# Transformer block: delta-rule mixer, differential attention, two-choice mixture of experts, LayerNorm

A Trainium2 kernel in Tile, and a series of changes to it. Each change is traced through the code, then its result is given.

The kernel runs 512 tokens of width 1024 as four row tiles of 128 tokens, with most large products done as three matmuls over high and low halves of the operands (`mm3`). Tiles of tags "B" and "M" share 19 and 17 slots (7 for "M" in the later pool), and matmul results pass through three "G" and five "T" banks before ScalarE and VectorE evacuate them. After the mixer and attention, `route` turns each token's two expert choices into slot indices; rows are gathered per expert from `h1d`, and experts 0 to 13 are scattered with addition into the DRAM tile `acc`. Experts 14 and 15 stay on chip in `to_row` and `ykeep`, and `finish` adds them by matmul to the rows of `acc`, normalises and stores. Semaphores are derived from the recorded accesses, while `strict`, `fenced` and `behind` add program-order edges; `beyond` handles experts with more than 128 tokens and then repeats `finish`.

## The inputs

The reference program's inputs, by name, type and shape:

~~~text
x: float32 [1, 512, 1024]
p: float32 [1, 1, 512, 256]
emb_ln_g: float32 [1024]
emb_ln_b: float32 [1024]
w_in: float32 [1, 1024, 5640]
b_in: float32 [1, 5640]
conv_w: float32 [1, 4, 1536]
dn_a_log: float32 [1, 4]
dn_dt_bias: float32 [1, 4]
dn_norm_w: float32 [1, 128]
w_dn_o: float32 [1, 512, 1024]
da_lq1: float32 [1, 64]
da_lk1: float32 [1, 64]
da_lq2: float32 [1, 64]
da_lk2: float32 [1, 64]
da_subln_w: float32 [1, 128]
w_da_o: float32 [1, 512, 1024]
w_out: float32 [1, 1024, 1024]
ln1_g: float32 [1, 1024]
ln1_b: float32 [1, 1024]
w_router_group: float32 [1, 1024, 4]
b_router_group: float32 [1, 4]
w_router_expert: float32 [1, 1024, 16]
b_router_expert: float32 [1, 16]
w_exp_gate: float32 [1, 16, 1024, 256]
w_exp_up: float32 [1, 16, 1024, 256]
w_exp_down: float32 [1, 16, 256, 1024]
w_ple_gate: float32 [1, 1024, 1024]
b_ple_gate: float32 [1, 1024]
w_ple_proj: float32 [1, 256, 1024]
ln2_g: float32 [1, 1024]
ln2_b: float32 [1, 1024]
~~~

## The kernel

This version passes the check below. Parts that the changes do not touch are left out, as marked.

~~~python
import math
from contextlib import ExitStack, contextmanager
import concourse.bass as bass
import concourse.tile as tile
from concourse import mybir
from concourse._compat import with_exitstack
F32 = mybir.dt.float32
F32R = mybir.dt.float32r
BF16 = mybir.dt.bfloat16
I32 = mybir.dt.int32
AF = mybir.ActivationFunctionType
OP = mybir.AluOpType
AX = mybir.AxisListType
PSUM = bass.MemoryType.PSUM
DRAM = bass.MemoryType.DRAM
S = 512
D = 1024
NT = 4
NE = 16
ALPHA = 2.0 ** 0.25
LN_EPS = 1e-5
RMS_EPS = 1e-6
LAM_INIT = 0.8 - 0.6 * math.exp(-0.3 * 0)
BIG = 1e30
PGW = (262, 262, 262, 258)
PW = 504
C_EMBG, C_EMBB, C_BIN, C_CONV, C_DNW, C_SUB = 0, 8, 16, 56, 104, 105
NCOL = 106
R_ALOG, R_DT, R_LQ, R_LK = 0, 4, 8, 136
R_BB, R_BPG = 264, 784
R_EG, R_EB, R_G1, R_B1, R_G2, R_B2 = 1828, 2852, 3876, 4900, 5924, 6948
NROW = 7972
K_ID, K_U, K_ONE, K_CAP, K_M1, K_M2, K_IOTA, K_PID = 0, 128, 256, 384, 512, 576, 640, 768
K_DESC = 773
K_DIST = 780
NCST = 780 + 512
NKEEP = 780
NB, NM, NM2, NX, NY = 19, 17, 7, 3, 2
IFE, ALLL = 15, 0
KEEPR = 0
PREPAT = 0
POOLS = []
DEEP, FIRST = 2, 0
LOADS, SPLITS, PGL, AHEAD = 9, 4, 8, 3
def steps(gen):
    for _ in gen:
        pass
def weave(main, side, per):
    n = 0
    live = True
    for _ in main:
        n += 1
        if live and n % per == 0:
            live = next(side, None) is not None
    for _ in side:
        pass
@with_exitstack
def block_kernel(ctx, tc, x, pT, wA, wB, wO, wM, wPG, wPP, wE, wD, cols, rows, consts, out):
    nc = tc.nc
    PE, DVE, ACT, POOL = nc.tensor, nc.vector, nc.scalar, nc.gpsimd
    cp = ctx.enter_context(tc.tile_pool(name="cp", bufs=1))
    bp = ctx.enter_context(tc.tile_pool(name="bp", bufs=NB))
    sp = ctx.enter_context(tc.tile_pool(name="sp", bufs=3))
    mps = ExitStack()
    mp = mps.enter_context(tc.tile_pool(name="mp", bufs=NM))
    pg = ctx.enter_context(tc.tile_pool(name="pg", bufs=3, space=PSUM))
    pt = ctx.enter_context(tc.tile_pool(name="pt", bufs=5, space=PSUM))
    dp = ctx.enter_context(tc.tile_pool(name="dp", bufs=1, space=DRAM))
    n_tiles = [0]
    mids = [mp]
    def nm(base):
        n_tiles[0] += 1
        return f"{base}_{n_tiles[0]}"
    def big(shape, dt=F32, name="big"):
        return bp.tile([128] + list(shape), dt, name=nm(name), tag="B")
    def mid(shape, dt=F32, name="mid"):
        return mids[-1].tile([128] + list(shape), dt, name=nm(name), tag="M")
    def small(w, dt=F32, name="small"):
        return cp.tile([128, w], dt, name=nm(name))
    def tiny(w, name, dt=F32):
        return sp.tile([128, w], dt, name=name, tag="tiny4")
    def bank(name="ps"):
        return pt.tile([128, 512], F32, name=nm(name), tag="T")
    def gbank(name="pg"):
        return pg.tile([128, 512], F32, name=nm(name), tag="G")
    def h4(ap):
        return ap.rearrange("p (h d) -> p h d", h=4)
    def bc(ap2, n):
        return ap2.rearrange("p (h o) -> p h o", o=1).to_broadcast([128, 4, n])
    def row_ap(off, n):
        return bass.AP(tensor=rows.tensor, offset=rows.offset + off, ap=[[0, 128], [1, n]])
    @contextmanager
    def strict(*engines):
        traced = nc.cur_bb.bb.instructions
        n0 = len(traced)
        yield
        for eng in engines:
            mine = [i for i in traced[n0:] if i.engine == eng.engine]
            for a_, b_ in zip(mine, mine[1:]):
                tc.add_manual_dep(b_, a_.name, mybir.DependencyInfo(mybir.DependencyClass.NoSync, mybir.DependencyReason.DATA),
                                  reason="program order")
    @contextmanager
    def fenced(*engines):
        traced = nc.cur_bb.bb.instructions
        n0 = len(traced)
        last = {eng: next(i for i in reversed(traced) if i.engine == eng.engine) for eng in engines}
        yield
        for eng in engines:
            for i in traced[n0:]:
                if i.engine == eng.engine:
                    tc.add_manual_dep(i, last[eng].name, mybir.DependencyInfo(mybir.DependencyClass.NoSync, mybir.DependencyReason.DATA),
                                      reason="behind")
    def behind(eng):
        return tc.issue_after(next(i for i in reversed(nc.cur_bb.bb.instructions) if i.engine == eng.engine))
    NWARM = 12
# ... lines 116 to 120 left out
    cst = cp.tile([128, NKEEP], F32, name="cst")
# ... lines 122 to 124 left out
    def load_x(t):
        nc.sync.dma_start(xt[t // 2][:, t % 2, :], x[t * 128:(t + 1) * 128, :])
    def load_c0():
        nc.sync.dma_start(cst[:, 0:K_CAP], consts[:, 0:K_CAP])
    er, sel = mid([512], name="er")[:4], mid([512], name="sel")[:4]
    eh, el_, sr = (mid([512], F32R, name="es")[:4] for _ in range(3))
    EC = "AAAA"
    def split_emb():
        ACT.activation(eh, er, AF.Copy)
        DVE.tensor_copy(sr, sel)
        DVE.tensor_tensor(el_, er, eh.bitcast(F32), op=OP.subtract)
    def spread_emb(i):
        ps = bank("pse")
        sl = slice((i % 2) * 512, (i % 2 + 1) * 512)
        for j, part in enumerate((eh, el_)):
            PE.matmul(ps, sr[:, i * 128:(i + 1) * 128], part, start=j == 0, stop=j == 1)
        if EC[i] == "A":
            ACT.activation(emb[:, i // 2, sl], ps, AF.Copy)
        else:
            DVE.tensor_copy(emb[:, i // 2, sl], ps)
    col = cp.tile([128, NCOL], F32, name="col")
# ... lines 146 to 153 left out
    half = cp.tile([128, 32], F32, name="half")
    POOL.memset(half[:, :16], -0.5)
    POOL.memset(half[:, 16:], 0.5)
    junk = cp.tile([128, 128], F32, name="junk")
    def pool_pow(out_ap, in_ap, n, neg=True):
        e = half[:, 0:n] if neg else half[:, 16:16 + n]
        POOL.tensor_tensor(out_ap, in_ap, e, op=OP.pow)
# ... lines 161 to 183 left out
    loads = []
    def flat(ap, nd):
        return ap if nd == 2 else ap.rearrange("p a b -> p (a b)")
    def load_to(n):
        while nload[0] < min(n, len(stream)):
# ... lines 189 to 197 left out
            if i >= where["E", (FIRST, 0)]:
                tc.add_manual_dep(loads[i], loads[i - DEEP].name,
                                  mybir.DependencyInfo(mybir.DependencyClass.Sync, mybir.DependencyReason.DATA), reason="few loads in flight")
            nload[0] += 1
    def split_to(n, lo_eng=DVE):
        while nsplit[0] < min(n, 2 * len(stream)):
# ... lines 204 to 214 left out
            nsplit[0] += 1
    def weights(kind, idx, loads=3, splits=2):
        n = where[kind, idx]
        n2 = stream[n][3][0] // 2
        load_to(n + 1 + loads)
        def get(k, sl=slice(None)):
            j, kk = divmod(k, n2)
            split_to(2 * n + j + 1 + splits)
            hl = parts[n, j]
            return hl[:, 0, kk, sl], hl[:, 1, kk, sl]
        return get
    def mm3(ps, n, term):
        for i in range(n):
            (lh, ll), (rh, rl) = term(i)
            PE.matmul(ps, lh, rh, start=i == 0, stop=False)
            PE.matmul(ps, lh, rl, start=False, stop=False)
            PE.matmul(ps, ll, rh, start=False, stop=i == n - 1)
            yield 1
    for ch in "prw01c32":
# ... lines 234 to 238 left out
        elif ch == "p":
            nc.sync.dma_start(ptile, pT)
        elif ch == "w":
            load_to(1)
        else:
            load_x(int(ch))
    load_to(3)
    nc.sync.dma_start(col, cols)
    nc.sync.dma_start(cst[:, K_CAP:], consts[:, K_CAP:NKEEP])
    rw = small(R_LQ, name="rw")
    nc.sync.dma_start(rw, row_ap(0, R_LQ))
    bb = [mid([260], name="bb") for _ in range(2)]
    for i in range(2):
        nc.sync.dma_start(bb[i], row_ap(R_BB + 260 * i, 260))
    ppd = dp.tile([S, D], F32, name="ppd")
    pth = big([2, 512], F32R, name="pth")
    ptl = big([2, 512], F32R, name="ptl")
    def split_p(eng):
        ACT.activation(pth, ptile, AF.Copy)
        eng.tensor_tensor(ptl, ptile, pth.bitcast(F32), op=OP.subtract)
    def ple_proj():
        w = weights("PP", 0, loads=2, splits=0)
        po = [big([2, 1024], name="PPo") for _ in range(2)]
        for t in range(NT):
            tq = slice(t * 128, (t + 1) * 128)
            for nh in range(2):
                ps = gbank()
                sl = slice(nh * 512, (nh + 1) * 512)
                yield from mm3(ps, 2, lambda k: ((pth[:, k, tq], ptl[:, k, tq]), w(k, sl)))
                ACT.activation(po[t // 2][:, t % 2, sl], ps, AF.Copy, scale=0.5 / ALPHA)
            nc.sync.dma_start(ppd[tq, :], po[t // 2][:, t % 2, :])
    hTh = [big([4, 512], F32R, name="hTh") for _ in range(2)]
    hTl = [big([4, 512], F32R, name="hTl") for _ in range(2)]
    h0d = dp.tile([S, D], F32, name="h0d")
    def row_stats(src, r, eps):
        st = sp.tile([128, 2, 6], F32, name="bnst")
        mv = sp.tile([128, 2], F32, name="bnmv", tag="tiny4")
        for i in range(2):
            DVE.bn_stats(st[:, i, :], src[:, i * 512:(i + 1) * 512])
        DVE.bn_aggr(mv, st)
        ve = tiny(1, "bnve")
        DVE.tensor_scalar(ve, mv[:, 1:2], eps, None, op0=OP.add)
        pool_pow(r, ve, 1)
        return mv[:, 0:1]
    rstd0 = small(4, name="rstd0")
    def affine(ht, mu, r, gb):
        DVE.scalar_tensor_tensor(ht, ht, mu, gb[:, 0, :], op0=OP.subtract, op1=OP.mult)
        DVE.scalar_tensor_tensor(ht, ht, r, gb[:, 1, :], op0=OP.mult, op1=OP.add)
    def norm_rows(ht, r, gb, eps=LN_EPS):
        affine(ht, row_stats(ht, r, eps), r, gb)
    def turn_rows(ht, hh, hl, tq):
        for kk in range(2):
            ps = bank("psh")
            for k in range(4):
                PE.transpose(ps[:, k * 128:(k + 1) * 128], ht[:, (kk * 4 + k) * 128:(kk * 4 + k + 1) * 128], ident)
            ACT.activation(hh[kk][:, :, tq], h4(ps), AF.Copy)
            DVE.tensor_tensor(hl[kk][:, :, tq], h4(ps), hh[kk][:, :, tq].bitcast(F32), op=OP.subtract)
    def x_rows(t):
        return xt[t // 2][:, t % 2, :]
    def stats0(t):
        return row_stats(x_rows(t), rstd0[:, t:t + 1], LN_EPS)
    def keep0(t):
        nc.sync.dma_start(h0d[t * 128:(t + 1) * 128, :], x_rows(t))
    def turn0(t):
        turn_rows(x_rows(t), hTh, hTl, slice(t * 128, (t + 1) * 128))
# ... lines 304 to 306 left out
    def cut0(t):
        return tuple(v[:, t:t + 1] for v in (nmu0, ss0, rstd0))
    def sums0(t):
        nmu, ss, rs = cut0(t)
        z = mus[t] = big([1024], name="z0")
        ACT.activation(z, x_rows(t), AF.Copy, accum_out=nmu)
        DVE.tensor_scalar(nmu, nmu, -1.0 / D, None, op0=OP.mult)
    def squares0(t):
        nmu, ss, rs = cut0(t)
        ACT.activation(mus[t], x_rows(t), AF.Square, bias=nmu, accum_out=ss)
        DVE.tensor_scalar(ss, ss, 1.0 / D, LN_EPS, op0=OP.mult, op1=OP.add)
        pool_pow(rs, ss, 1)
        DVE.tensor_tensor(nmu, nmu, rs, op=OP.mult)
    def bias0(t):
        nmu, _, rs = cut0(t)
        DVE.scalar_tensor_tensor(nmu, mus[t], -1.0, rs, op0=OP.mult, op1=OP.mult)
    def white0(t):
        nmu, _, rs = cut0(t)
        ACT.activation(x_rows(t), x_rows(t), AF.Identity, bias=nmu, scale=rs)
    def hk(k):
        return hTh[k // 4][:, k % 4, :], hTl[k // 4][:, k % 4, :]
    def cut(pair, tq):
        return pair[0][:, tq], pair[1][:, tq]
    ple = ple_proj()
    def ple_steps(n):
        for _ in range(n):
            next(ple, None)
    VB = big([4, 520], name="VB")
    def vda(c, t):
        w = weights("B", c)
        ps = gbank()
        tq = slice(t * 128, (t + 1) * 128)
        steps(mm3(ps[:, :260], 8, lambda k: (cut(hk(k), tq), w(k))))
        DVE.tensor_tensor(VB[:, t, c * 260:(c + 1) * 260], ps[:, :260], bb[c], op=OP.add)
# ... lines 341 to 371 left out
    HEAD = "E0 pP s2 e1 m0 e3 e2 e0 l1 l1 u1 l1 l1 l1 a0 l1 q1 l1 m3 l1 t0 w1 l1 l1 a3 l1 g1P s3 b1P s4 l99 t3 v00 t1 m2 v13 v11 a2 v01 l1 v03 t2 v10 v02 v12"
    with strict(PE, DVE, ACT, POOL):
        for k in HEAD.split():
            token(k)
    for t in range(NT):
        keep0(t)
    bw3, dnw, nbq, hb, ndum = (small(n, name="k") for n in (12, 2, 4, 16, 1))
    eal = small(4, name="eal")
    with behind(DVE):
        DVE.tensor_tensor(bw3, col[:, C_BIN:C_BIN + 12], col[:, C_CONV + 3:C_CONV + 48:4], op=OP.mult)
        DVE.tensor_scalar(dnw[:, 0:1], col[:, C_DNW:C_DNW + 1], 0.5, None, op0=OP.mult)
        DVE.tensor_scalar(dnw[:, 1:2], col[:, C_SUB:C_SUB + 1], 1.0 - LAM_INIT, None, op0=OP.mult)
        DVE.tensor_scalar(nbq, col[:, C_BIN + 16:C_BIN + 20], -0.125, None, op0=OP.mult)
        DVE.tensor_scalar(hb, col[:, C_BIN + 24:C_BIN + 40], 0.5, None, op0=OP.mult)
        DVE.tensor_scalar(ndum, dummy, -1.0, None, op0=OP.mult)
    with behind(ACT):
        ACT.activation(eal, rw[:, R_ALOG:R_ALOG + 4], AF.Exp)
    def proj(c, use):
        w = weights("A", c)
        for i in range(2):
            ps = gbank()
            yield from mm3(ps, 8, lambda k: (w(k, slice(i * 128, (i + 1) * 128)), hk(k)))
            use(2 * c + i, ps)
    def bcol(b):
        return col[:, C_BIN + b:C_BIN + b + 1]
    def conv_to(dst, b0):
        def use(b, ps):
            pad = mid([515], name="pad")
            POOL.memset(pad[:, 0:3], 0.0)
            w = [col[:, C_CONV + 4 * b + j:C_CONV + 4 * b + j + 1] for j in range(4)]
            ACT.activation(pad[:, 3:515], ps, AF.Identity, bias=bcol(b))
            acc = mid([512], name="acc")
            ACT.activation(acc, ps, AF.Identity, bias=bw3[:, b:b + 1], scale=w[3])
# ... lines 405 to 410 left out
    def projs(c0, use):
        yield from proj(c0, use)
        yield from proj(c0 + 1, use)
    KT = big([4, 512], name="KT")
    with fenced(DVE, ACT):
        steps(projs(0, conv_to(KT, 0)))
    b2 = cp.tile([128, 4, 4], F32, name="b2")
    ACT.activation(b2, VB[:, :, 256:260], AF.Tanh, scale=0.5)
    DVE.tensor_scalar(b2, b2, 1.0, 0.5, op0=OP.add, op1=OP.mult)
    ax = cp.tile([128, 4, 4], F32, name="ax")
    DVE.tensor_tensor(ax, VB[:, :, 516:520],
                      rw[:, R_DT:R_DT + 4].rearrange("p (o h) -> p o h", o=1).to_broadcast([128, 4, 4]), op=OP.add)
    aa = cp.tile([128, 4, 4], F32, name="aa")
# ... lines 424 to 427 left out
    gg = cp.tile([128, 4, 4], F32, name="gg")
# ... lines 429 to 435 left out
    PT = big([4, 4, 128], name="PT")
    AT = big([4, 4, 128], name="AT")
    X = big([4, 4, 128], name="X")
    T = big([4, 4, 128], name="T")
    KG = big([3, 4, 128], name="KG")
    PX = big([2, 32, 32], name="PX")
    PB, XB = PX[:64, 0], PX[:64, 1]
    PBd = dp.tile([4, 4, 4, 32, 32], F32, name="PBd")
    XBd = dp.tile([4, 4, 4, 32, 32], F32, name="XBd")
    def hcol(a, c, h):
        return a[:, c * 4 + h:c * 4 + h + 1]
    def prep_k():
# ... lines 448 to 474 left out
        for c in range(4):
# ... lines 476 to 480 left out
            E = AT[:, c]
# ... lines 482 to 489 left out
            P_ = PT[:, c]
# ... lines 491 to 500 left out
        TB = mid([256], name="TB")[:64]
# ... lines 502 to 515 left out
    QT = big([4, 512], name="QT")
    VT = big([4, 512], name="VT")
    def qv():
        yield from projs(2, conv_to(QT, 4))
        yield from projs(4, conv_to(VT, 8))
    weave(qv(), prep_k(), 1)
    ZG = big([4, 512], name="ZG")
    OR = big([4, 4, 128], name="OR")
    def zgate(b, ps):
        zb = mid([512], name="zb")
        ACT.activation(zb, ps, AF.Identity, bias=bcol(b))
        th = mid([512], name="zth")
        ACT.activation(th, zb, AF.Tanh, scale=0.5)
        DVE.scalar_tensor_tensor(ZG[:, b - 12, :], th, 1.0, zb, op0=OP.add, op1=OP.mult)
    KA = big([4, 512], name="KA")
    QA = big([4, 512], name="QA")
    def to_qa(b, ps):
        ACT.activation(QA[:, b - 16, :], ps, AF.Identity, bias=nbq[:, b - 16:b - 15], scale=-0.125)
    def to_ka(b, ps):
        ACT.activation(KA[:, b - 20, :], ps, AF.Identity, bias=bcol(b))
    def zqk():
        yield from proj(7, zgate)
        yield from projs(8, to_qa)
        yield from projs(10, to_ka)
    def inverse():
# ... lines 541 to 557 left out
        def ev(a):
            return a.rearrange("p h (n t s) -> p h n t s", n=2, t=2)[:, :, :, 0, :]
        def od(a):
            return a.rearrange("p h (n t s) -> p h n t s", n=2, t=2)[:, :, :, 1, :]
        def q4(a):
            return a.rearrange("p (h n s) -> p h n s", h=4, n=2)
        mk = cst[:, K_M1:K_M1 + 64].rearrange("p (o n s) -> p o n s", o=1, n=2).to_broadcast([128, 4, 2, 32])
        Zs = []
        for c in range(4):
# ... lines 567 to 569 left out
            Z = mid([4, 128], name="Z")
# ... lines 571 to 584 left out
        for c in range(4):
# ... lines 586 to 588 left out
            Z = mid([4, 64], name="Z2")
# ... lines 590 to 598 left out
    def scan():
        ST = None
        for c in range(4):
# ... lines 602 to 624 left out
            if c < 3:
# ... lines 626 to 628 left out
                SN = mid([4, 128], name="ST")
# ... lines 630 to 650 left out
            if c < 3:
                ST = SN
# ... lines 653 to 659 left out
    OHL = {}
    def split_o(c, po):
        tk = slice(c * 128, (c + 1) * 128)
        oh, ol = OHL[0]
        f = mid([4, 128], name="of")
        DVE.scalar_tensor_tensor(f, h4(po), dnw[:, 0:1], ZG[:, :, tk], op0=OP.mult, op1=OP.mult)
        ACT.activation(oh[:, :, tk], f, AF.Copy)
        DVE.tensor_tensor(ol[:, :, tk], f, oh[:, :, tk].bitcast(F32), op=OP.subtract)
    def dn_out():
        OHL[0] = (big([4, 512], F32R, name="OH"), big([4, 512], F32R, name="OL"))
        for c in range(4):
            po = bank("po")
            for h in range(4):
                PE.transpose(po[:, h * 128:(h + 1) * 128], OR[:, c, h, :], ident)
            split_o(c, po)
            yield 1
    def delta():
        yield from inverse()
        yield from scan()
        yield from dn_out()
# ... lines 680 to 691 left out
    AB = big([4, 512], name="AB")
# ... lines 693 to 695 left out
    LO, HI = slice(0, 64), slice(64, 128)
    def attention():
        OHL[1] = (big([4, 512], F32R, name="AH"), big([4, 512], F32R, name="AL"))
        st = {}
        def prep(h):
            q, k = QA[:, h, :], KA[:, h, :]
            for m, (own, other) in enumerate(((LO, HI), (HI, LO))):
                qs, ks, kl = (mid([512], F32R, name=n) for n in ("qs", "ks", "kl"))
                ACT.activation(qs[own], q[own], AF.Copy)
                DVE.tensor_tensor(qs[other], q[own], qs[own].bitcast(F32), op=OP.subtract)
                ACT.activation(ks[own], k[own], AF.Copy)
                POOL.tensor_copy(ks[other], ks[own])
                DVE.tensor_tensor(kl[own], k[own], ks[own].bitcast(F32), op=OP.subtract)
                POOL.tensor_copy(kl[other], kl[own])
                st["q", h, m], st["k", h, m], st["kl", h, m] = qs, ks, kl
            st["s0", h] = sp.tile([128, 4], F32, name="s0", tag="s0")
        def score(i):
            h, qt = divmod(i, 4)
            n = (qt + 1) * 128
            tq = slice(qt * 128, (qt + 1) * 128)
            s0 = st["s0", h]
            mn, s1, cc = tiny(2, "mn"), tiny(1, "s1"), tiny(1, "cc")
            P01 = []
            for m in range(2):
                qs, ks, kl = st["q", h, m], st["k", h, m], st["kl", h, m]
                ps = bank("psc")
                PE.matmul(ps[:, :n], qs[:, tq], ks[:, :n], start=True, stop=False)
                PE.matmul(ps[:, :n], qs[:, tq], kl[:, :n], start=False, stop=True)
                tt = mid([512], name="tt")
                DVE.tensor_tensor_reduce(tt[:, :n], ps[:, :n], AB[:, h, 512 - n:], scale=1.0, scalar=3.0e38, op0=OP.add,
                                         op1=OP.min, accum_out=mn[:, m:m + 1])
                ACT.activation(tt[:, :n], tt[:, :n], AF.Exp, bias=mn[:, m:m + 1], scale=-1.0,
                               accum_out=(s0[:, qt:qt + 1] if m == 0 else s1))
                P01.append(tt)
            DVE.reciprocal(cc, s1)
            DVE.tensor_scalar(cc, cc, s0[:, qt:qt + 1], nlam, op0=OP.mult, op1=OP.mult)
            DVE.scalar_tensor_tensor(P01[0][:, :n], P01[1][:, :n], cc, P01[0][:, :n], op0=OP.mult, op1=OP.add)
            st["a", i] = P01[0]
        def turn(i):
            qt = i % 4
            a = st.pop(("a", i))
            ps = bank("pat")
            for k in range(qt + 1):
                PE.transpose(ps[:, k * 128:(k + 1) * 128], a[:, k * 128:(k + 1) * 128], ident)
            aT = mid([512], name="aT")
            ACT.activation(aT[:, :(qt + 1) * 128], ps[:, :(qt + 1) * 128], AF.Copy)
            st["aT", i] = aT
# ... lines 743 to 763 left out
        def finish(h):
            on = st.pop(("on", h))
            ps = bank("pot")
            for t in range(4):
                PE.transpose(ps[:, t * 128:(t + 1) * 128], on[:, t, :], ident)
            oh, ol = OHL[1][0][:, h, :], OHL[1][1][:, h, :]
            f = mid([512], name="of")
            DVE.tensor_scalar(f, ps, dnw[:, 1:2], None, op0=OP.mult)
            ACT.activation(oh, ps, AF.Copy, scale=dnw[:, 1:2])
            DVE.tensor_tensor(ol, f, oh.bitcast(F32), op=OP.subtract)
# ... lines 774 to 790 left out
    MHL = {}
# ... lines 792 to 794 left out
            def gate(b, ps):
                th = mid([512], name="gth")
                ACT.activation(th, ps, AF.Tanh, bias=hb[:, b - 24:b - 23], scale=0.5)
                ths.append(th)
# ... lines 799 to 823 left out
    mids.append(ctx.enter_context(tc.tile_pool(name="mq", bufs=NM2)))
    hp = ctx.enter_context(tc.tile_pool(name="hp", bufs=2))
    XR = [hp.tile([128, 1024], F32, name=f"xr{i}", tag=f"xr{i}", bufs=1) for i in range(NX)]
    for xr in XR:
        POOL.memset(xr, 0.0)
    MH, ML = MHL[0], MHL[1]
    ln1 = big([2, 1024], name="ln1")
    nc.sync.dma_start(ln1.rearrange("p a b -> p (a b)"), row_ap(R_G1, 2048))
    h1d = dp.tile([S, D], F32, name="h1d")
    H1H = [big([4, 512], F32R, name="H1H") for _ in range(2)]
    H1L = [big([4, 512], F32R, name="H1L") for _ in range(2)]
    rstd1 = small(4, name="rstd1")
    bpg = small(1044, name="bpg")
    nc.sync.dma_start(bpg, row_ap(R_BPG, 1044))
    LG = cp.tile([128, 4, 20], F32, name="LG")
    acc = dp.tile([S + 128, D], F32, name="acc")
    def two(hi, lo, k):
        return hi[k // 4][:, k % 4, :], lo[k // 4][:, k % 4, :]
    def wout(nh, t):
        tq = slice(t * 128, (t + 1) * 128)
        ps = gbank()
        w = [weights("M", 2 * nh + i, loads=4, splits=3) for i in range(2)]
        steps(mm3(ps, 8, lambda k: (cut(two(MH, ML, k), tq), w[k // 4](k % 4))))
        s1 = h1[t // 2][:, t % 2, nh * 512:(nh + 1) * 512]
        DVE.scalar_tensor_tensor(s1, ps, 0.5 / ALPHA, s1, op0=OP.mult, op1=OP.add)
    def ln1_rows(t):
        tq = slice(t * 128, (t + 1) * 128)
        ht = h1[t // 2][:, t % 2, :]
        norm_rows(ht, rstd1[:, t:t + 1], ln1, LN_EPS / ALPHA ** 2)
        nc.sync.dma_start(h1d[tq, :], ht)
    def ln1_turn(t):
        turn_rows(h1[t // 2][:, t % 2, :], H1H, H1L, slice(t * 128, (t + 1) * 128))
# ... lines 856 to 866 left out
    def gate_p_use(c, t, ps, n, o, c0):
        xb = mid([262], name="xb")
        d0 = c0 + o - 20
        e0 = d0 - PW * (c // 2)
        pp = PP[c // 2][:, t, e0:e0 + n - o]
        DVE.tensor_tensor(xb[:, :n - o], ps[:, o:n], bpg[:, c0 + o:c0 + n], op=OP.add)
        ACT.activation(xb[:, :n - o], xb[:, :n - o], AF.Tanh, scale=0.5)
        DVE.scalar_tensor_tensor(pp, xb[:, :n - o], 1.0, pp, op0=OP.add, op1=OP.mult)
        DVE.tensor_tensor(pp, h1[t // 2][:, t % 2, d0:d0 + n - o], pp, op=OP.add)
        if c % 2:
            nc.sync.dma_start(acc[t * 128:(t + 1) * 128, PW * (c // 2):PW + (D - PW) * (c // 2)], PP[c // 2][:, t, :])
    for t in range(NT):
        wout(0, t)
    PP = [big([4, PW], name="PP"), big([4, D - PW], name="PP")]
# ... lines 881 to 887 left out
    RT = {}
    def route():
        def t3(n, name, dt=F32):
            return cp.tile([128, 4, n], dt, name=nm(name))
        def t1(name):
            return cp.tile([128, 4], F32, name=nm(name))
        def b3(a, n):
            return a.rearrange("p (t o) -> p t o", o=1).to_broadcast([128, 4, n])
# ... lines 896 to 916 left out
        pr = cp.tile([128, 4, 4, 4], F32, name="rpr")
        l4 = t3(4, "l4")
        for t in range(4):
            DVE.tensor_tensor(pr[:, t], LG[:, t, 4:20].rearrange("p (g e) -> p g e", g=4),
                              og[:, t, :].rearrange("p (g o) -> p g o", o=1).to_broadcast([128, 4, 4]), op=OP.mult)
            DVE.tensor_reduce(l4[:, t, :], pr[:, t].rearrange("p g e -> p e g"), axis=AX.X, op=OP.add)
        m1, o1 = first_max(l4, "r1")
        DVE.scalar_tensor_tensor(l4, o1, -BIG, l4, op0=OP.mult, op1=OP.add)
# ... lines 925 to 931 left out
        W12 = cp.tile([128, 8], F32, name="W12")
        DVE.tensor_tensor(W12[:, 0:4], gv, den, op=OP.mult)
        DVE.tensor_tensor(W12[:, 4:8], W12[:, 0:4], x2, op=OP.mult)
        R = cp.tile([128, 8, 48], F32, name="Rr")
        mx = cp.tile([128, 4, 16], BF16, name="mx")
        for c, o_ in enumerate((o1, o2)):
            for t in range(4):
                DVE.tensor_tensor(R[:, c * 4 + t, 32:48].rearrange("p (g e) -> p g e", g=4),
                                  og[:, t, :].rearrange("p (g o) -> p g o", o=1).to_broadcast([128, 4, 4]),
                                  o_[:, t, :].rearrange("p (o e) -> p o e", o=1).to_broadcast([128, 4, 4]), op=OP.mult)
        DVE.tensor_tensor(mx, R[:, 0:4, 32:48], R[:, 4:8, 32:48], op=OP.add)
        ob = cp.tile([128, 128], BF16, name="ob")
        ub = cp.tile([128, 128], BF16, name="ub")
        with behind(DVE):
            DVE.tensor_copy(ob, ones)
            DVE.tensor_tensor(ub, upper, ident, op=OP.subtract)
        yield 1
        pp = bank("ppos")
        PE.matmul(pp[:, 0:64], ub, mx.rearrange("p a b -> p (a b)"), start=True, stop=False)
        for t in range(3):
            PE.matmul(pp[:, (t + 1) * 16:64], ob, mx[:, t:t + 1, :].to_broadcast([128, 3 - t, 16]), start=False, stop=t == 2)
        pc = bank("pcnt")
        for t in range(4):
# ... lines 955 to 958 left out
        pos = cp.tile([128, 8], F32, name="pos")
        DVE.tensor_reduce(pos, R[:, :, 0:16], axis=AX.X, op=OP.add)
        for c in range(2):
            DVE.tensor_tensor(R[:, c * 4:c * 4 + 4, 0:16], R[:, c * 4:c * 4 + 4, 32:48], b3(pid, 16), op=OP.mult)
        DVE.tensor_tensor(R[:, :, 16:32], R[:, :, 32:48],
                          W12.rearrange("p (t o) -> p t o", o=1).to_broadcast([128, 8, 16]), op=OP.mult)
        cn = cp.tile([128, 17], F32, name="cn")
        DVE.tensor_copy(cn[:, 0:16], pc[:, 0:16])
        DVE.tensor_reduce(cn[:, 16:17], cn[:, 0:16], axis=AX.X, op=OP.max)
        ci = cp.tile([128, 17], I32, name="ci")
        DVE.tensor_copy(ci, cn)
        RT["n"], RT["R"], RT["pos"] = ci, R, pos
        yield 1
        RT["s"], RT["w"] = slots(0)
    def slots(b):
        pos = RT["pos"]
        if b:
            pos = sp.tile([128, 8], F32, name="posb", bufs=1)
            DVE.tensor_scalar(pos, RT["pos"], -128.0 * b, None, op0=OP.add)
        pi = bank("pidx")
        for c in range(8):
            oh = sp.tile([128, 128], F32, name="oh", tag="oh")
            DVE.tensor_scalar(oh, iota, pos[:, c:c + 1], None, op0=OP.is_equal)
            PE.matmul(pi[:, 0:48], oh, RT["R"][:, c, :], start=c == 0, stop=c == 7)
        tw = cp.tile([128, 16], F32, name=nm("tw"))
        DVE.tensor_copy(tw, pi[:, 16:32])
        tf = cp.tile([128, 16], F32, name=nm("tf"))
        DVE.tensor_scalar(tf, pi[:, 32:48], ndum, dummy, op0=OP.mult, op1=OP.add)
        DVE.tensor_tensor(tf, tf, pi[:, 0:16], op=OP.add)
        ts_ = cp.tile([128, 16], I32, name=nm("ts"))
        DVE.tensor_copy(ts_, tf)
        if not b:
            RT["row"] = tf
        return ts_, tw
    def half_slot(name):
        return hp.tile([128, 1024], F32, name=nm(name), tag=name, bufs=NY)
    def gather(idx, n):
        xr = XR[n % NX]
        POOL.indirect_dma_start(out=xr, out_offset=None, in_=h1d, in_offset=bass.IndirectOffsetOnAxis(ap=idx, axis=0),
                                bounds_check=S - 1, oob_is_err=False)
        return xr
    def turn_x(xr, split, xT=None):
        xT = big([2, 8, 128], F32R if split else F32, name="xT") if xT is None else xT
        for kk in range(2):
            ps = bank("psx")
            for k in range(4):
                PE.transpose(ps[:, k * 128:(k + 1) * 128], xr[:, (kk * 4 + k) * 128:(kk * 4 + k + 1) * 128], ident)
            ks = slice(kk * 4, kk * 4 + 4)
            ACT.activation(xT[:, 0, ks, :], h4(ps), AF.Copy)
            if split:
                DVE.tensor_tensor(xT[:, 1, ks, :], h4(ps), xT[:, 0, ks, :].bitcast(F32), op=OP.subtract)
        return xT
    def up(xT, gu, mmul, th=None):
        ps = gbank("pup")
        steps(mmul(ps, 8, lambda k: ((xT[:, 0, k, :], xT[:, 1, k, :]), gu(k))))
        th = mid([512], name="eth") if th is None else th
        ACT.activation(th[:, :256], ps[:, :256], AF.Tanh, scale=0.5)
        DVE.scalar_tensor_tensor(th[:, :256], th[:, :256], 1.0, ps[:, :256], op0=OP.add, op1=OP.mult)
        DVE.tensor_tensor(th[:, 256:], th[:, :256], ps[:, 256:], op=OP.mult)
        return th
    def turn_h(th, split, hT=None):
        ps = bank("psf")
        for f in range(2):
            PE.transpose(ps[:, f * 128:(f + 1) * 128], th[:, 256 + f * 128:256 + (f + 1) * 128], ident)
        hT = mid([2, 2, 128], F32R if split else F32, name="hT") if hT is None else hT
        p3 = ps[:, :256].rearrange("p (k d) -> p k d", k=2)
        ACT.activation(hT[:, 0], p3, AF.Copy)
        if split:
            DVE.tensor_tensor(hT[:, 1], p3, hT[:, 0].bitcast(F32), op=OP.subtract)
        return hT
    def down(hT, dw, wcol, idxs, mmul, keep=None, y=None):
        y = half_slot("y") if keep is None and y is None else y
        for nh in range(2):
            ps = gbank("pdn")
            sl = slice(nh * 512, (nh + 1) * 512)
            steps(mmul(ps, 2, lambda f: ((hT[:, 0, f, :], hT[:, 1, f, :]), dw(f, sl))))
            if keep is not None:
                ACT.activation(keep[:, 0, sl], ps, AF.Copy, scale=wcol)
                DVE.scalar_tensor_tensor(keep[:, 1, sl], ps, wcol, keep[:, 0, sl].bitcast(F32), op0=OP.mult, op1=OP.subtract)
                continue
            ACT.activation(y[:, sl], ps, AF.Copy, scale=wcol)
        if keep is not None:
            return
        POOL.indirect_dma_start(out=acc, out_offset=bass.IndirectOffsetOnAxis(ap=idxs, axis=0), in_=y, in_offset=None,
                                compute_op=OP.add)
    def ecol(n, e):
        return RT[n][:, e:e + 1]
    for t in range(3):
        gate_p_use(0, t, *gate_p(0, t))
# ... lines 1048 to 1055 left out
    for t in (1, 2):
        gate_p_use(1, t, *q[t - 1])
    units = [(1, 3)] + [(c, t) for c in (2, 3) for t in range(NT)]
    def unit():
        if units:
            c, t = units.pop(0)
            gate_p_use(c, t, *gate_p(c, t))
    unit()
    next(rt)
    q = gate_p(*units[0])
    steps(rt)
    rows_of = {e: gather(ecol("s", e), e) for e in range(AHEAD)}
    gate_p_use(*units.pop(0), *q)
    while units:
        unit()
    zero = mid([512], name="zero")
    POOL.memset(zero, 0.0)
    for i in range(2):
        nc.sync.dma_start(acc[S:S + 128, i * 512:(i + 1) * 512], zero)
    xTs = {0: turn_x(rows_of.pop(0), True)}
    hTs = {}
    def ahead(e):
        return LOADS
    def finish_expert(e):
        down(hTs.pop(e), weights("D", e, loads=ahead(e), splits=SPLITS), ecol("w", e), ecol("s", e), mm3)
    LAST = (NE - 2, NE - 1)
    to_row, ykeep = {}, {}
    def keep_expert(e):
        to_row[e] = big([4, 128], F32R, name="to_row")
        ykeep[e] = big([2, 1024], F32R, name="ykeep")
        for t in range(NT):
            DVE.tensor_scalar(to_row[e][:, t, :], iota, 128.0 * t, RT["row"][:, e:e + 1], op0=OP.add, op1=OP.is_equal)
        down(hTs.pop(e), weights("D", e), ecol("w", e), None, mm3, keep=ykeep[e])
    def mm1(ps, n, term):
        for i in range(n):
            (l, _), (r, _) = term(i)
            PE.matmul(ps, l, r, start=i == 0, stop=i == n - 1)
            yield 1
    def beyond():
        top = nc.values_load(RT["n"][:1, 16:17], min_val=0, max_val=S)
        with tc.If(top > 128):
            sd = dp.tile([3, 128, 16], I32, name="ovs")
            wd = dp.tile([3, 128, 16], F32, name="ovw")
            for b in range(1, 4):
                ts_, tw = slots(b)
                nc.sync.dma_start(sd[b - 1], ts_)
                nc.sync.dma_start(wd[b - 1], tw)
            we = [big([4, 512], name="we") for _ in range(2)]
            wd_ = big([2, 1024], name="wd")
            xT, th, hT = big([2, 8, 128], name="xT"), mid([512], name="eth"), mid([2, 2, 128], name="hT")
            y = half_slot("y")
            is_, iw = tiny(1, "is", I32), tiny(1, "iw")
            with tc.For_i(0, NE, 1) as e:
                cnt = nc.values_load(RT["n"][:1, bass.ds(e, 1)], min_val=0, max_val=S)
                for b in range(1, 4):
                    with tc.If(cnt > 128 * b):
                        nc.sync.dma_start(is_, sd[b - 1, :, bass.ds(e, 1)])
                        nc.sync.dma_start(iw, wd[b - 1, :, bass.ds(e, 1)])
                        for kh in range(2):
                            nc.sync.dma_start(flat(we[kh], 3), wE[bass.ds(e, 1), kh].rearrange("o p a b -> (o p) (a b)"))
                        nc.sync.dma_start(flat(wd_, 3), wD[bass.ds(e, 1)].rearrange("o p a b -> (o p) (a b)"))
                        turn_x(gather(is_, 0), False, xT)
                        up(xT, lambda k: (we[k // 4][:, k % 4, :], None), mm1, th)
                        turn_h(th, False, hT)
                        down(hT, lambda f, sl: (wd_[:, f, sl], None), iw, is_, mm1, y=y)
            finish()
    for e in range(NE):
        if e + AHEAD < NE:
            rows_of[e + AHEAD] = gather(ecol("s", e + AHEAD), e + AHEAD)
        if e == IFE:
            at = [big([2, 1024], name="at") for _ in range(2)]
            ln2 = big([2, 1024], name="ln2")
        gus = [weights("E", (e, i), loads=ahead(e), splits=SPLITS) for i in range(2)]
        th = up(xTs.pop(e), lambda k: gus[k // 4](k % 4), mm3)
        if e + 1 < NE:
            xTs[e + 1] = turn_x(rows_of.pop(e + 1), True)
        if e - 1 in LAST:
            keep_expert(e - 1)
        elif e:
            finish_expert(e - 1)
        hTs[e] = turn_h(th, True)
    keep_expert(NE - 1)
    nc.sync.dma_start(ln2.rearrange("p a b -> p (a b)"), row_ap(R_G2, 2048))
    CUT = 704
    def finish():
        for t in range(NT):
            r = at[t // 2][:, t % 2, :]
            nc.sync.dma_start(r, acc[t * 128:(t + 1) * 128, :])
        for t in range(NT):
            r = at[t // 2][:, t % 2, :]
            rs = sp.tile([128, 2], F32, name="rs")
            for nh in range(2):
                ps = bank("plast")
                sl = slice(nh * 512, (nh + 1) * 512)
                for e in LAST:
                    for i in range(2):
                        PE.matmul(ps, to_row[e][:, t, :], ykeep[e][:, i, sl], start=e == LAST[0] and i == 0,
                                  stop=e == LAST[1] and i == 1)
                DVE.tensor_tensor_reduce(r[:, sl], ps, r[:, sl], scale=1.0, scalar=0.0, op0=OP.add, op1=OP.add,
                                         accum_out=rs[:, nh:nh + 1])
            nmu, ss, sd, nb = (sp.tile([128, 1], F32, name=n) for n in ("nmu", "ss", "sd", "nb"))
            DVE.tensor_scalar(nmu, rs[:, 0:1], rs[:, 1:2], -1.0 / D, op0=OP.add, op1=OP.mult)
            z = big([1024], name="z")
            ACT.activation(z, r, AF.Square, bias=nmu, accum_out=ss)
            DVE.tensor_scalar(ss, ss, 1.0 / D, LN_EPS / ALPHA ** 2, op0=OP.mult, op1=OP.add)
            pool_pow(sd, ss, 1)
            DVE.tensor_tensor(nb, nmu, sd, op=OP.mult)
            ACT.activation(z, r, AF.Identity, bias=nb, scale=sd)
            for eng, sl in ((DVE, slice(0, CUT)), (POOL, slice(CUT, D))):
                eng.tensor_tensor(z[:, sl], z[:, sl], ln2[:, 0, sl], op=OP.mult)
                eng.tensor_tensor(z[:, sl], z[:, sl], ln2[:, 1, sl], op=OP.add)
            nc.sync.dma_start(out[t * 128:(t + 1) * 128, :], z)
    finish()
    beyond()
def lay_out(i):
# ... lines 1171 to 1174 left out
    def kblk(m):
        n = m.shape[1]
        return m.reshape(-1, 128, n).transpose(1, 0, 2)
    starts = [512, 768, 0, 256, 1024, 1280, 1536, 1792, 2056, 2312, 2568, 2824]
    starts += [3592 + 256 * j for j in range(8)]
# ... lines 1180 to 1194 left out
    wE = gu.reshape(16, 2, 4, 128, 512).transpose(0, 1, 3, 2, 4)
    wD = a["w_exp_down"][0].reshape(16, 2, 128, 1024).transpose(0, 2, 1, 3)
    bi = a["b_in"][0]
    cols = np.zeros((128, NCOL), f)
    cols[:, C_EMBG:C_EMBG + 8] = a["emb_ln_g"].reshape(8, 128).T
    cols[:, C_EMBB:C_EMBB + 8] = a["emb_ln_b"].reshape(8, 128).T
    bstart = [s + 128 * j for s in starts for j in range(2)]
    cstart = bstart[:12]
    for n, s in enumerate(bstart):
        cols[:, C_BIN + n] = bi[s:s + 128]
    for n, s in enumerate(cstart):
        cols[:, C_CONV + 4 * n:C_CONV + 4 * n + 4] = a["conv_w"][0][:, s:s + 128].T
    cols[:, C_DNW] = a["dn_norm_w"][0]
    cols[:, C_SUB] = a["da_subln_w"][0]
    rows = np.concatenate([
        a["dn_a_log"][0], a["dn_dt_bias"][0], a["da_lq1"][0], a["da_lq2"][0], a["da_lk1"][0], a["da_lk2"][0],
        bi[3080:3336], bi[2048:2052], bi[3336:3592], bi[2052:2056],
        a["b_router_group"][0], a["b_router_expert"][0], a["b_ple_gate"][0],
        a["emb_ln_g"], a["emb_ln_b"], a["ln1_g"][0], a["ln1_b"][0], a["ln2_g"][0], a["ln2_b"][0]]).reshape(1, NROW)
    cst = np.zeros((128, NCST + 512), f)
    cst[:4, NCST:] = np.repeat(np.eye(4), 128, 1)
# ... lines 1216 to 1221 left out
    j32 = np.array([0, 64]).repeat(32) + np.tile(np.arange(32), 2)
# ... lines 1223 to 1230 left out
    arrays = {
        "x": a["x"].reshape(S, D), "pT": a["p"].reshape(S, 256).T.reshape(2, 128, S).transpose(1, 0, 2),
        "wA": wA, "wB": wB, "wO": wO, "wM": wM, "wPG": wPG, "wPP": wPP, "wE": wE, "wD": wD,
        "cols": cols, "rows": rows, "consts": cst}
    return {k: np.ascontiguousarray(v) for k, v in arrays.items()}
_ARGS = ["x", "pT", "wA", "wB", "wO", "wM", "wPG", "wPP", "wE", "wD", "cols", "rows", "consts"]
def kernel(**inputs):
    import concourse.bacc as _bacc
    import concourse.tile as _tile
    from concourse.bass_utils import run_bass_kernel_spmd as _run
    arrays = lay_out(inputs)
    nc = _bacc.Bacc("TRN2", target_bir_lowering=False, num_devices=1)
    args = [nc.dram_tensor(n, arrays[n].shape, mybir.dt.from_np(arrays[n].dtype), kind="ExternalInput").ap() for n in _ARGS]
    out = nc.dram_tensor("out", (S, D), F32, kind="ExternalOutput").ap()
    with _tile.TileContext(nc) as tc:
        block_kernel(tc, *args, out)
    r = _run(nc, [arrays], core_ids=[0])
    return r.results[0]["out"].reshape(1, S, D)
~~~

## The check

Each version is built for the chip and then run in the instruction-level simulator with its race detector on. The run must end, and the outputs must be finite and agree with the reference within bounds. A version can fail by a data race (a PSUM bank conflict among them), a semaphore race, a deadlock, NaN or inf, wrong values, a read of memory that it has not written, or a refusal by the build. The simulator fills memory that was never written with NaN and refuses most reads of bytes that still belong to an earlier tile. Tile gives a tile its slot at its first write; tiles of one tag take their slots in the order in which the code first writes them, while other ready work may be reordered; a deadlock over slots is found when the kernel is built.

## Change 1, to the kernel above

~~~diff
--- before.py
+++ after.py
@@ -25,7 +25,8 @@
 PGW = (262, 262, 262, 258)
 PW = 504
 C_EMBG, C_EMBB, C_BIN, C_CONV, C_DNW, C_SUB = 0, 8, 16, 56, 104, 105
-NCOL = 106
+C_G2, C_B2 = 106, 114
+NCOL = 122
 R_ALOG, R_DT, R_LQ, R_LK = 0, 4, 8, 136
 R_BB, R_BPG = 264, 784
 R_EG, R_EB, R_G1, R_B1, R_G2, R_B2 = 1828, 2852, 3876, 4900, 5924, 6948
@@ -1124,7 +1125,6 @@
             rows_of[e + AHEAD] = gather(ecol("s", e + AHEAD), e + AHEAD)
         if e == IFE:
             at = [big([2, 1024], name="at") for _ in range(2)]
-            ln2 = big([2, 1024], name="ln2")
         gus = [weights("E", (e, i), loads=ahead(e), splits=SPLITS) for i in range(2)]
         th = up(xTs.pop(e), lambda k: gus[k // 4](k % 4), mm3)
         if e + 1 < NE:
@@ -1135,8 +1135,7 @@
             finish_expert(e - 1)
         hTs[e] = turn_h(th, True)
     keep_expert(NE - 1)
-    nc.sync.dma_start(ln2.rearrange("p a b -> p (a b)"), row_ap(R_G2, 2048))
-    CUT = 704
+    EVAC = ("AAAAVAAA",) * 3 + ("AVAVAVAV",)
     def finish():
         for t in range(NT):
             r = at[t // 2][:, t % 2, :]
@@ -1153,18 +1152,27 @@
                                   stop=e == LAST[1] and i == 1)
                 DVE.tensor_tensor_reduce(r[:, sl], ps, r[:, sl], scale=1.0, scalar=0.0, op0=OP.add, op1=OP.add,
                                          accum_out=rs[:, nh:nh + 1])
-            nmu, ss, sd, nb = (sp.tile([128, 1], F32, name=n) for n in ("nmu", "ss", "sd", "nb"))
+            nmu, ss, sd = (sp.tile([128, 1], F32, name=n) for n in ("nmu", "ss", "sd"))
             DVE.tensor_scalar(nmu, rs[:, 0:1], rs[:, 1:2], -1.0 / D, op0=OP.add, op1=OP.mult)
             z = big([1024], name="z")
             ACT.activation(z, r, AF.Square, bias=nmu, accum_out=ss)
             DVE.tensor_scalar(ss, ss, 1.0 / D, LN_EPS / ALPHA ** 2, op0=OP.mult, op1=OP.add)
             pool_pow(sd, ss, 1)
-            DVE.tensor_tensor(nb, nmu, sd, op=OP.mult)
-            ACT.activation(z, r, AF.Identity, bias=nb, scale=sd)
-            for eng, sl in ((DVE, slice(0, CUT)), (POOL, slice(CUT, D))):
-                eng.tensor_tensor(z[:, sl], z[:, sl], ln2[:, 0, sl], op=OP.mult)
-                eng.tensor_tensor(z[:, sl], z[:, sl], ln2[:, 1, sl], op=OP.add)
-            nc.sync.dma_start(out[t * 128:(t + 1) * 128, :], z)
+            DVE.tensor_scalar(r, r, nmu, sd, op0=OP.add, op1=OP.mult)
+            for kk in range(2):
+                ps = gbank("pzt")
+                for k in range(4):
+                    j = kk * 4 + k
+                    PE.transpose(ps[:, k * 128:(k + 1) * 128], r[:, j * 128:(j + 1) * 128], ident)
+                for k in range(4):
+                    j = kk * 4 + k
+                    zj, pj = z[:, j * 128:(j + 1) * 128], ps[:, k * 128:(k + 1) * 128]
+                    g, b = col[:, C_G2 + j:C_G2 + j + 1], col[:, C_B2 + j:C_B2 + j + 1]
+                    if EVAC[t][j] == "A":
+                        ACT.activation(zj, pj, AF.Identity, bias=b, scale=g)
+                    else:
+                        DVE.tensor_scalar(zj, pj, g, b, op0=OP.mult, op1=OP.add)
+            nc.sync.dma_start(out[t], z)
     finish()
     beyond()
 def lay_out(i):
@@ -1206,6 +1214,8 @@
         cols[:, C_CONV + 4 * n:C_CONV + 4 * n + 4] = a["conv_w"][0][:, s:s + 128].T
     cols[:, C_DNW] = a["dn_norm_w"][0]
     cols[:, C_SUB] = a["da_subln_w"][0]
+    cols[:, C_G2:C_G2 + 8] = a["ln2_g"][0].reshape(8, 128).T
+    cols[:, C_B2:C_B2 + 8] = a["ln2_b"][0].reshape(8, 128).T
     rows = np.concatenate([
         a["dn_a_log"][0], a["dn_dt_bias"][0], a["da_lq1"][0], a["da_lq2"][0], a["da_lk1"][0], a["da_lk2"][0],
         bi[3080:3336], bi[2048:2052], bi[3336:3592], bi[2052:2056],
@@ -1241,8 +1251,8 @@
     arrays = lay_out(inputs)
     nc = _bacc.Bacc("TRN2", target_bir_lowering=False, num_devices=1)
     args = [nc.dram_tensor(n, arrays[n].shape, mybir.dt.from_np(arrays[n].dtype), kind="ExternalInput").ap() for n in _ARGS]
-    out = nc.dram_tensor("out", (S, D), F32, kind="ExternalOutput").ap()
+    out = nc.dram_tensor("out", (NT, 128, D), F32, kind="ExternalOutput").ap()
     with _tile.TileContext(nc) as tc:
         block_kernel(tc, *args, out)
     r = _run(nc, [arrays], core_ids=[0])
-    return r.results[0]["out"].reshape(1, S, D)
+    return r.results[0]["out"].reshape(NT, 128, 8, 128).transpose(0, 3, 2, 1).reshape(1, S, D)
~~~

The final LayerNorm now normalises `r` in place, transposes it through `gbank` tiles, applies gain and bias as per-partition columns of `col`, and stores transposed blocks that the host reorders. Two things are to be checked: whether the host's `transpose(0, 3, 2, 1)` exactly inverts the layout that `finish` writes to `out[t]`, and whether `C_G2 + j` and `C_B2 + j` match the features on each block's partitions.

`PE.transpose(ps[:, k * 128:(k + 1) * 128], r[:, j * 128:(j + 1) * 128], ident)` turns 128 tokens by 128 features. In block j, partition p is feature 128j + p and free index q is token 128t + q, so `out[t]` at (p, 128j + q) holds that token and feature. `reshape(NT, 128, 8, 128)` names the axes t, p, j, q. `transpose(0, 3, 2, 1)` makes them t, q, j, p, and the last reshape gives row 128t + q, column 128j + p. That inverts the layout exactly.

`a["ln2_g"][0].reshape(8, 128).T` puts gain 128j + p in row p of column `C_G2 + j`, and the bias line does the same from `C_B2`. Columns 106 to 121 fit `NCOL = 122`, and `nc.sync.dma_start(col, cols)` loads them all. The Trainium skill (ScalarE: Activation LUTs) gives an activation as func(scale * in + bias), so the `"A"` branch forms g * x + b; the other branch does mult then add. Each partition meets its own feature's gain and bias. Normalising `r` in place is safe for a repeated `finish`, which reloads `r` from `acc`.

Verdict: it passes the check.

Result: the version passed the check.

## Change 2, to the kernel above

This one passes the check and is taken as given; a later change starts from it.

~~~diff
--- before.py
+++ after.py
@@ -36,7 +36,7 @@
 NCST = 780 + 512
 NKEEP = 780
 NB, NM, NM2, NX, NY = 19, 17, 7, 3, 2
-IFE, ALLL = 15, 0
+IFE, ALLL = 14, 0
 KEEPR = 0
 PREPAT = 0
 POOLS = []
@@ -251,6 +251,14 @@
     for i in range(2):
         nc.sync.dma_start(bb[i], row_ap(R_BB + 260 * i, 260))
     ppd = dp.tile([S, D], F32, name="ppd")
+    planes = dp.tile([2 * S, D], F32, name="planes")
+    nil = mid([512], name="nil")
+    POOL.memset(nil, 0.0)
+    def clear_planes():
+        dst = planes.rearrange("(p r) (a b) -> p (r a) b", r=8, b=512)
+        for i in range(4):
+            nc.sync.dma_start(dst[:, 4 * i:4 * i + 4, :],
+                              nil.rearrange("p (o b) -> p o b", o=1).to_broadcast([128, 4, 512]))
     pth = big([2, 512], F32R, name="pth")
     ptl = big([2, 512], F32R, name="ptl")
     def split_p(eng):
~~~

## Change 3, on top of change 2

~~~diff
--- before.py
+++ after.py
@@ -394,6 +394,7 @@
         DVE.tensor_scalar(ndum, dummy, -1.0, None, op0=OP.mult)
     with behind(ACT):
         ACT.activation(eal, rw[:, R_ALOG:R_ALOG + 4], AF.Exp)
+    clear_planes()
     def proj(c, use):
         w = weights("A", c)
         for i in range(2):
@@ -844,7 +845,7 @@
     bpg = small(1044, name="bpg")
     nc.sync.dma_start(bpg, row_ap(R_BPG, 1044))
     LG = cp.tile([128, 4, 20], F32, name="LG")
-    acc = dp.tile([S + 128, D], F32, name="acc")
+    acc = dp.tile([S, D], F32, name="acc")
     def two(hi, lo, k):
         return hi[k // 4][:, k % 4, :], lo[k // 4][:, k % 4, :]
     def wout(nh, t):
@@ -940,7 +941,8 @@
         W12 = cp.tile([128, 8], F32, name="W12")
         DVE.tensor_tensor(W12[:, 0:4], gv, den, op=OP.mult)
         DVE.tensor_tensor(W12[:, 4:8], W12[:, 0:4], x2, op=OP.mult)
-        R = cp.tile([128, 8, 48], F32, name="Rr")
+        R = cp.tile([128, 8, 64], F32, name="Rr")
+        POOL.memset(R[:, 0:4, 48:64], 0.0)
         mx = cp.tile([128, 4, 16], BF16, name="mx")
         for c, o_ in enumerate((o1, o2)):
             for t in range(4):
@@ -948,6 +950,7 @@
                                   og[:, t, :].rearrange("p (g o) -> p g o", o=1).to_broadcast([128, 4, 4]),
                                   o_[:, t, :].rearrange("p (o e) -> p o e", o=1).to_broadcast([128, 4, 4]), op=OP.mult)
         DVE.tensor_tensor(mx, R[:, 0:4, 32:48], R[:, 4:8, 32:48], op=OP.add)
+        DVE.tensor_copy(R[:, 4:8, 48:64], R[:, 4:8, 32:48])
         ob = cp.tile([128, 128], BF16, name="ob")
         ub = cp.tile([128, 128], BF16, name="ub")
         with behind(DVE):
@@ -977,7 +980,7 @@
         DVE.tensor_copy(ci, cn)
         RT["n"], RT["R"], RT["pos"] = ci, R, pos
         yield 1
-        RT["s"], RT["w"] = slots(0)
+        RT["s"], RT["w"], RT["d"] = slots(0)
     def slots(b):
         pos = RT["pos"]
         if b:
@@ -987,7 +990,7 @@
         for c in range(8):
             oh = sp.tile([128, 128], F32, name="oh", tag="oh")
             DVE.tensor_scalar(oh, iota, pos[:, c:c + 1], None, op0=OP.is_equal)
-            PE.matmul(pi[:, 0:48], oh, RT["R"][:, c, :], start=c == 0, stop=c == 7)
+            PE.matmul(pi[:, 0:64], oh, RT["R"][:, c, :], start=c == 0, stop=c == 7)
         tw = cp.tile([128, 16], F32, name=nm("tw"))
         DVE.tensor_copy(tw, pi[:, 16:32])
         tf = cp.tile([128, 16], F32, name=nm("tf"))
@@ -997,7 +1000,11 @@
         DVE.tensor_copy(ts_, tf)
         if not b:
             RT["row"] = tf
-        return ts_, tw
+        td = cp.tile([128, 16], F32, name=nm("td"))
+        DVE.scalar_tensor_tensor(td, tf, 2.0, pi[:, 48:64], op0=OP.mult, op1=OP.add)
+        td_ = cp.tile([128, 16], I32, name=nm("tdi"))
+        DVE.tensor_copy(td_, td)
+        return ts_, tw, td_
     def half_slot(name):
         return hp.tile([128, 1024], F32, name=nm(name), tag=name, bufs=NY)
     def gather(idx, n):
@@ -1047,8 +1054,8 @@
             ACT.activation(y[:, sl], ps, AF.Copy, scale=wcol)
         if keep is not None:
             return
-        POOL.indirect_dma_start(out=acc, out_offset=bass.IndirectOffsetOnAxis(ap=idxs, axis=0), in_=y, in_offset=None,
-                                compute_op=OP.add)
+        POOL.indirect_dma_start(out=planes, out_offset=bass.IndirectOffsetOnAxis(ap=idxs, axis=0), in_=y, in_offset=None,
+                                bounds_check=2 * S - 1, oob_is_err=False)
     def ecol(n, e):
         return RT[n][:, e:e + 1]
     for t in range(3):
@@ -1076,18 +1083,27 @@
     gate_p_use(*units.pop(0), *q)
     while units:
         unit()
-    zero = mid([512], name="zero")
-    POOL.memset(zero, 0.0)
-    for i in range(2):
-        nc.sync.dma_start(acc[S:S + 128, i * 512:(i + 1) * 512], zero)
     xTs = {0: turn_x(rows_of.pop(0), True)}
     hTs = {}
     def ahead(e):
         return LOADS
     def finish_expert(e):
-        down(hTs.pop(e), weights("D", e, loads=ahead(e), splits=SPLITS), ecol("w", e), ecol("s", e), mm3)
+        down(hTs.pop(e), weights("D", e, loads=ahead(e), splits=SPLITS), ecol("w", e), ecol("d", e), mm3)
     LAST = (NE - 2, NE - 1)
     to_row, ykeep = {}, {}
+    at, pl, ln2 = [], [], None
+    def load_base():
+        for t in range(NT):
+            nc.sync.dma_start(at[t // 2][:, t % 2, :], acc[t * 128:(t + 1) * 128, :])
+    def load_planes():
+        pl[:] = [big([2, 1024], name="pl") for _ in range(NT)]
+        for t in range(NT):
+            nc.sync.dma_start(pl[t].rearrange("p c d -> p (c d)"),
+                              planes[t * 256:(t + 1) * 256, :].rearrange("(p c) d -> p (c d)", c=2))
+    def add_planes():
+        for t in range(NT):
+            for c in range(2):
+                DVE.tensor_tensor(at[t // 2][:, t % 2, :], at[t // 2][:, t % 2, :], pl[t][:, c, :], op=OP.add)
     def keep_expert(e):
         to_row[e] = big([4, 128], F32R, name="to_row")
         ykeep[e] = big([2, 1024], F32R, name="ykeep")
@@ -1104,21 +1120,24 @@
         with tc.If(top > 128):
             sd = dp.tile([3, 128, 16], I32, name="ovs")
             wd = dp.tile([3, 128, 16], F32, name="ovw")
+            dd = dp.tile([3, 128, 16], I32, name="ovd")
             for b in range(1, 4):
-                ts_, tw = slots(b)
+                ts_, tw, td = slots(b)
                 nc.sync.dma_start(sd[b - 1], ts_)
                 nc.sync.dma_start(wd[b - 1], tw)
+                nc.sync.dma_start(dd[b - 1], td)
             we = [big([4, 512], name="we") for _ in range(2)]
             wd_ = big([2, 1024], name="wd")
             xT, th, hT = big([2, 8, 128], name="xT"), mid([512], name="eth"), mid([2, 2, 128], name="hT")
             y = half_slot("y")
-            is_, iw = tiny(1, "is", I32), tiny(1, "iw")
+            is_, iw, id_ = tiny(1, "is", I32), tiny(1, "iw"), tiny(1, "id", I32)
             with tc.For_i(0, NE, 1) as e:
                 cnt = nc.values_load(RT["n"][:1, bass.ds(e, 1)], min_val=0, max_val=S)
                 for b in range(1, 4):
                     with tc.If(cnt > 128 * b):
                         nc.sync.dma_start(is_, sd[b - 1, :, bass.ds(e, 1)])
                         nc.sync.dma_start(iw, wd[b - 1, :, bass.ds(e, 1)])
+                        nc.sync.dma_start(id_, dd[b - 1, :, bass.ds(e, 1)])
                         for kh in range(2):
                             nc.sync.dma_start(flat(we[kh], 3), wE[bass.ds(e, 1), kh].rearrange("o p a b -> (o p) (a b)"))
                         nc.sync.dma_start(flat(wd_, 3), wD[bass.ds(e, 1)].rearrange("o p a b -> (o p) (a b)"))
~~~

Expert rows are now scattered without accumulation into `planes` at indices from `slots`, `acc` shrinks to `S` rows, and helpers for loading and adding the planes are defined. Two things are to be checked: whether every index tile passed to `down`, including the one in `beyond`, addresses rows of `planes`, and whether the rows scattered into `planes` are added to `r` before `finish` normalises it.

In `slots`, `td` is 2 * `tf` plus `pi[:, 48:64]`. Columns 48 to 63 of `R` are 0 for first choices and the one-hot for second choices, so a filled slot gives 2 * token + choice, 0 to 1023, the rows of `planes`. `finish_expert` passes `ecol("d", e)`, that index. `beyond` loads `id_` but passes `is_` to `down`: token 300's second choice belongs in row 601 and would go to row 300. This second fault sits under `tc.If(top > 128)`, and `finish()` is called before `beyond()`.

`finish` fills `r` by `nc.sync.dma_start(r, acc[t * 128:(t + 1) * 128, :])`, then adds `to_row[e]` times `ykeep[e]` for `LAST`, experts 14 and 15. Experts 0 to 13 were scattered by `down` into `planes`, no longer into `acc`. Only `load_planes` reads `planes` and only `add_planes` adds those tiles; both are defined and neither is called. Every call of `finish`, including the one in `beyond`, normalises rows that lack 14 of the 16 experts. The output is finite and wrong.

Verdict: it gives wrong values.

Result: the version gave wrong values.

~~~text
output 0 (1, 512, 1024): relative error 1.077e-01 (under 2e-2 is asked for); farthest at (0, 121, 192): 1.093923807144165 for -5.033489227294922
~~~

## Change 4, on top of change 1

~~~diff
--- before.py
+++ after.py
@@ -1255,4 +1255,4 @@
     with _tile.TileContext(nc) as tc:
         block_kernel(tc, *args, out)
     r = _run(nc, [arrays], core_ids=[0])
-    return r.results[0]["out"].reshape(NT, 128, 8, 128).transpose(0, 3, 2, 1).reshape(1, S, D)
+    return r.results[0]["out"].reshape(1, S, D)
~~~

The host now returns the `out` array with a plain reshape to `(1, S, D)` in place of the reshape, transpose and reshape. Two things are to be checked: whether each `z` tile stored to `out[t]` has tokens on its partitions and features along its free dimension, and whether flattening `(NT, 128, D)` in memory order gives the token and feature order of the reference.

`z` is filled block by block from `ps`, and each block of `ps` is `PE.transpose` of `r[:, j * 128:(j + 1) * 128]`. `r` has tokens on its partitions, so the transposed block has features there: partition p is feature 128j + p, and free index q is token 128t + q. The column operands `g` and `b` agree with this, since they hold one gain and one bias per partition. `nc.sync.dma_start(out[t], z)` stores the tile as it stands, so `z` does not have tokens on its partitions.

Flattening `(NT, 128, D)` in memory order reads (t, p, 128j + q) as token 128t + p, feature 128j + q. The stored value there is token 128t + q, feature 128j + p. Row 1, column 0 of the result, for example, is token 0's feature 1. In each 128 by 128 block only the 128 entries with p = q land correctly; the other 16256 are swapped with their mirror entries. Everything is finite and every element is written, but the returned array has each block transposed against the reference.

Verdict: it gives wrong values.

Result: the version gave wrong values.

~~~text
output 0 (1, 512, 1024): relative error 1.410e+00 (under 2e-2 is asked for); farthest at (0, 494, 487): -12.325356483459473 for 40.49953842163086
~~~

## Change 5, to the kernel above

~~~diff
--- before.py
+++ after.py
@@ -706,21 +706,21 @@
                 ACT.activation(ks[own], k[own], AF.Copy)
                 POOL.tensor_copy(ks[other], ks[own])
                 DVE.tensor_tensor(kl[own], k[own], ks[own].bitcast(F32), op=OP.subtract)
-                POOL.tensor_copy(kl[other], kl[own])
-                st["q", h, m], st["k", h, m], st["kl", h, m] = qs, ks, kl
+                st["q", h, m], st["k", h, m] = qs, ks
+            st["kl", h] = kl
             st["s0", h] = sp.tile([128, 4], F32, name="s0", tag="s0")
         def score(i):
             h, qt = divmod(i, 4)
             n = (qt + 1) * 128
             tq = slice(qt * 128, (qt + 1) * 128)
-            s0 = st["s0", h]
+            s0, kl = st["s0", h], st["kl", h]
             mn, s1, cc = tiny(2, "mn"), tiny(1, "s1"), tiny(1, "cc")
             P01 = []
-            for m in range(2):
-                qs, ks, kl = st["q", h, m], st["k", h, m], st["kl", h, m]
+            for m, own in enumerate((LO, HI)):
+                qs, ks = st["q", h, m], st["k", h, m]
                 ps = bank("psc")
                 PE.matmul(ps[:, :n], qs[:, tq], ks[:, :n], start=True, stop=False)
-                PE.matmul(ps[:, :n], qs[:, tq], kl[:, :n], start=False, stop=True)
+                PE.matmul(ps[:, :n], qs[own, tq], kl[own, :n], start=False, stop=True)
                 tt = mid([512], name="tt")
                 DVE.tensor_tensor_reduce(tt[:, :n], ps[:, :n], AB[:, h, 512 - n:], scale=1.0, scalar=3.0e38, op0=OP.add,
                                          op1=OP.min, accum_out=mn[:, m:m + 1])
~~~

The copy of `kl` to the other partition half is dropped, one `kl` per head is kept for both maps, and the second score matmul contracts only the `own` half. Two things are to be checked: whether the half-height matmul on `qs[own, tq]` adds every correction term the bounds need to `ps`, and whether the tile in `st["kl", h]` has both `LO` and `HI` written before `score` reads them.

`qs[own]` holds the high part of q and `qs[other]` its low part; both halves of `ks` hold the high part of k. The first matmul contracts 128 partitions and adds high·high and low·high. The second now contracts 64 partitions, `qs[own, tq]` with `kl[own, :n]`, and adds high·low. These are the same three products that `mm3` keeps; only low·low is gone, so this place holds.

`prep` runs its loop twice, and each pass requests fresh `qs`, `ks` and `kl` tiles by `mid`. Pass 0 writes `kl[LO]` of its tile, and pass 1 writes `kl[HI]` of a different tile. `st["kl", h] = kl` stands after the loop and keeps the second tile, whose partitions 0 to 63 nobody writes.

`score` at m = 0 has `own` = `LO`, and `PE.matmul(ps[:, :n], qs[own, tq], kl[own, :n], start=False, stop=True)` reads those 64 partitions. The 17 "M" slots are recycled, so those bytes still belong to an earlier tile, and the read is refused. A chip would add stale data to the scores.

Verdict: it reads memory that it has not written, or goes out of bounds.

Result: the version read memory that it had not written, or went out of bounds.

~~~text
RuntimeError: Attempt to read data for sbuf tensor kl_313_2185 (id: 231) accessed memory that's potentially conflicting with
  - vt_261_1848 (line 77, id: 191)
~~~
